# A change to a kernel

A Trainium2 kernel in raw Bass for eight cores. Each change is traced through the code before it is run; then its result is given, and at the end why.

## The inputs

From the reference program:

~~~python
D_MODEL = 1024
BATCH = 2
SEQ = 8192
DEPTH = 1
POOL_WIDTH = D_MODEL // 2
POOL_WINDOWS = (2, 4, 8, 16)
N_POOL_GROUPS = len(POOL_WINDOWS)
POOL_GROUP = POOL_WIDTH // N_POOL_GROUPS
ATTN_WIDTH = D_MODEL // 2
N_HEADS = 4
HEAD_DIM = ATTN_WIDTH // (2 * N_HEADS)
V_DIM = 2 * HEAD_DIM
Q_BLOCK = 128
N_BRANCHES = 2
D_FF = 4 * D_MODEL
IN_WIDTH = POOL_WIDTH + 2 * ATTN_WIDTH + N_HEADS * V_DIM + N_BRANCHES * D_MODEL
EPS = 1e-6
def setup_inputs(seed: int = 0) -> dict:
    key = jax.random.key(seed)
    ks = jax.random.split(key, 20)
    f32 = jnp.float32
    nrm = lambda k, shape, s: (jax.random.normal(k, shape, f32) * s).astype(f32)
    return {
        "x": nrm(ks[0], (BATCH, SEQ, D_MODEL), 1.0),
        "norm1_g": 1.0 + nrm(ks[1], (DEPTH, D_MODEL), 0.05),
        "w_in": nrm(ks[2], (DEPTH, D_MODEL, IN_WIDTH), D_MODEL ** -0.5),
        "gate_b": nrm(ks[3], (DEPTH, N_BRANCHES * D_MODEL), 0.02),
        "pool_w": nrm(ks[4], (DEPTH, N_POOL_GROUPS, POOL_GROUP, POOL_GROUP), POOL_GROUP ** -0.5),
        "pool_scale": 1.0 + nrm(ks[5], (DEPTH, POOL_WIDTH), 0.05),
        "q_norm_g": 1.0 + nrm(ks[6], (DEPTH, HEAD_DIM), 0.05),
        "k_norm_g": 1.0 + nrm(ks[7], (DEPTH, HEAD_DIM), 0.05),
        "lambda_q1": nrm(ks[8], (DEPTH, HEAD_DIM), 0.1),
        "lambda_k1": nrm(ks[9], (DEPTH, HEAD_DIM), 0.1),
        "lambda_q2": nrm(ks[10], (DEPTH, HEAD_DIM), 0.1),
        "lambda_k2": nrm(ks[11], (DEPTH, HEAD_DIM), 0.1),
        "subln_g": 1.0 + nrm(ks[12], (DEPTH, V_DIM), 0.05),
        "w_branch_a": nrm(ks[13], (DEPTH, POOL_WIDTH, D_MODEL), POOL_WIDTH ** -0.5),
        "w_branch_b": nrm(ks[14], (DEPTH, N_HEADS * V_DIM, D_MODEL), (N_HEADS * V_DIM) ** -0.5),
        "w_out": nrm(ks[15], (DEPTH, D_MODEL, D_MODEL), D_MODEL ** -0.5),
        "norm2_g": 1.0 + nrm(ks[16], (DEPTH, D_MODEL), 0.05),
        "w_ff1": nrm(ks[17], (DEPTH, D_MODEL, D_FF), D_MODEL ** -0.5),
        "w_ff2": nrm(ks[18], (DEPTH, D_FF, D_MODEL), D_FF ** -0.5),
    }
~~~

## The kernel

This version passes the check below. Parts that the changes do not touch are left out, as marked.

~~~python
import math
from contextlib import ExitStack
import numpy as np
import concourse.bass as bass
import concourse.mybir as mybir
from concourse.bass_utils import run_bass_kernel_spmd
from concourse.alu_op_type import AluOpType as ALU
F32 = mybir.dt.float32
BF16 = mybir.dt.bfloat16
U8 = mybir.dt.uint8
AF = mybir.ActivationFunctionType
D = 1024
SEQ = 8192
NCORES = 8
SCALE = 0.125
EPS = 1e-6
SLOPES = [2.0 ** (-8.0 * (h + 1) / 4) for h in range(4)]
LAMBDA_INIT = 0.8 - 0.6 * math.exp(-0.3 * 0)
POOL_W = (2, 4, 8, 16)
NG = 16
SCRATCH = 8192
ARENA_BYTES = 212736 + 16384 - SCRATCH
GB = 8256
VS = 130
NPT = 4
LAG = 2
class Job:
    def __init__(self, kind, n, by, **at):
        self.kind = kind
        self.n = n
        self.by = by
        self.at = at
        self.num = None
        self.bank = None
        self.before = None
        self.ev = None
        self.nb = 0
        self.post = None
    def __getitem__(self, k):
        return self.at[k]
def head_order():
    return [(s, h) for s in (3, 2, 1, 0) for h in range(4)]
def make_tiles():
    tiles = []
    for idx, (s, h) in enumerate(head_order()):
        seen = set()
        lst = []
        for d in ([1, 2, 0] if s else [1, 0, 2]) + list(range(3, 4 * s + 4)):
            chunks = [(r, i) for r in ((1, 2, 3, 0) if d == 0 else range(4)) for i in range(max(0, d - 4 * s), 4)]
            for n in range(0, len(chunks), 4):
                four = chunks[n:n + 4]
                opens = set()
                for k, (r, i) in enumerate(four):
                    for c in range(2):
                        if (2 * i + c) // 3 not in seen:
                            seen.add((2 * i + c) // 3)
                            opens.add((k, c))
                lst.append(dict(idx=idx, s=s, h=h, d=d, chunks=four, opens=opens, first=False, last=False,
                                diag=(d == 0 and four[0][0] == 0)))
        lst[0]["first"] = True
        lst[-1]["last"] = True
        tiles += lst
    nd = 0
    for t in tiles:
        t["dn"] = nd
        nd += t["diag"]
    return tiles
def x_set(g):
    return g % 2 if g < 14 else 0
def x_before(g):
    return 14 if g == 15 else g - 2 if g > 1 else None
def x_next(g):
    return 15 if g == 14 else g + 2 if g < 13 else None
TILES = make_tiles()
NT = len(TILES)
STARTS = [i for i, t in enumerate(TILES) if t["first"]]
ENDS = [i for i, t in enumerate(TILES) if t["last"]]
V_BANK = (2, 4, 5, 7)
PV_ORDER = []
for _t in range(NT):
    if not TILES[_t]["diag"]:
        PV_ORDER.append(_t)
    if _t and TILES[_t - 1]["diag"]:
        PV_ORDER.append(_t - 1)
PV_AT = {t: n + 1 for n, t in enumerate(PV_ORDER)}
O_DONE = [[max(PV_AT[i] for i, t in enumerate(TILES) if t["idx"] == idx and min(c[1] for c in t["chunks"]) <= top) for top in (1, 2, 3)] for idx in range(16)]
class Plan:
    def __init__(self):
        self.steps = []
        self.pieces = []
        self.jobs = []
        self.on_bank = [None] * 8
        self.ev_n = {"act": 0, "dve": 0}
        self.rr = 0
        self.attn = True
        self.mix_n = 0
        self.build()
    def add(self, *step):
        self.steps.append(step)
    def project(self):
        add = self.add
        kq = self.pieces
        pend = []
        young, mid, old = [], [], []
        self.chunks = []
        self.stats = []
        self.scaled = []
        summed = {}
        def flush(keep):
            while len(pend) > keep:
                add("fin", pend.pop(0))
        def key(g, h):
            p = len(kq)
            kq.append((g, h))
            add("kq", p)
            pend.append(p)
            flush(1)
        def val(g, r):
            add("v", 4 * g + r)
            flush(0)
        def load(g):
            for c in range(4):
                add("xld", g, c)
        def sq(g, c):
            add("sq", len(self.chunks))
            young.append(len(self.chunks))
            self.chunks.append((g, c))
        def sums(qs):
            for q in qs:
                g, c = self.chunks[q]
                add("rmm", q)
                summed[g] = summed.get(g, 0) + 1
                if summed[g] == (2 if g == "halo" else 4):
                    add("rs", len(self.stats))
                    self.stats.append(g)
        def age():
            sums(old)
            old[:] = mid
            for q in young:
                add("part", q)
            mid[:] = young
            young[:] = []
        def scale(g, kc):
            assert g in self.stats
            add("scale", g, kc)
            self.scaled.append((g, kc))
            if g == "halo":
                if kc == 7:
                    add("hh")
                return
            nxt = x_next(g)
            if nxt is not None and kc % 2 == 1:
                add("xld", nxt, kc // 2)
            if kc == 7:
                add("hs", g)
        load(0)
        add("smalls")
        add("wts")
        add("wld", 0)
        load(1)
        add("wld", 1)
        add("wld", 2)
        add("warm", 64)
        for c in range(4):
            sq(0, c)
            add("warm", 28, c)
            age()
        add("wcast", 0, 0, "act")
        age()
        age()
        age()
        add("warm", 28)
        for c in range(1, 4):
            add("wcast", 0, c, "act")
        for kc in range(8):
            scale(0, kc)
        for c in range(4):
            sq(1, c)
            if c < 3:
                age()
        val(0, 0)
        age()
        age()
        age()
        for r in range(1, 4):
            for kc in (2 * r - 2, 2 * r - 1):
                scale(1, kc)
            val(0, r)
        scale(1, 6)
        scale(1, 7)
        for h in range(4):
            add("wcast", 1, h, "act")
            if h < 3:
                key(0, h)
                age()
        val(1, 0)
        key(0, 3)
        add("wcast", 2, 0, "dve")
        add("wcast", 2, 1, "dve")
        val(1, 1)
        add("wcast", 2, 2, "dve")
        add("wcast", 2, 3, "dve")
        key(1, 0)
        sq(2, 0)
        sq(2, 1)
        age()
        key(0, None)
        sq(2, 2)
        sq(2, 3)
        age()
        val(1, 2)
        age()
        key(1, 1)
        age()
        scale(2, 0)
        key(1, 2)
        scale(2, 1)
        scale(2, 2)
        val(1, 3)
        scale(2, 3)
        scale(2, 4)
        key(1, None)
        scale(2, 5)
        scale(2, 6)
        key(1, 3)
        scale(2, 7)
        add("late_consts")
        early = list(range(9))
        for g in range(2, NG):
            ps = []
            for r in range(4):
                ps += [("v", r), ("k", r)]
            ps += [("k", None)]
            if g == NG - 1:
                ps = [ps[i] for i in (0, 1, 8, 3, 2, 5, 7, 4, 6)]
            sq_at, sc_at = {}, {}
            if g == 2:
                sq_at = {0: [(3, 0), (3, 1)], 1: [(3, 2), (3, 3)], 5: [(4, 0)], 6: [(4, 1)], 7: [(4, 2)], 8: [(4, 3)]}
                sc_at = {4: (3, 2), 5: (3, 2), 6: (3, 2), 7: (3, 2)}
            elif g == 3:
                sq_at = {3 + c: [(5, c)] for c in range(4)}
                sc_at = {2: (4, 1), 3: (4, 2), 4: (4, 1), 5: (4, 2), 6: (4, 1), 7: (4, 1)}
            elif g < 13:
                sq_at = {1 + c: [(g + 2, c)] for c in range(4)}
                sc_at = {1: (g + 1, 2), 2: (g + 1, 1), 3: (g + 1, 2), 4: (g + 1, 1), 5: (g + 1, 1), 6: (g + 1, 1)}
                if g == 6:
                    sq_at.update({6: [("halo", 0)], 7: [("halo", 1)]})
                if g == 7:
                    sc_at.update({7: ("halo", 4), 8: ("halo", 4)})
            elif g == 13:
                sc_at = {1: (14, 2), 2: (14, 1), 3: (14, 2), 4: (14, 1), 5: (14, 1), 6: (14, 1)}
                sq_at = {7: [(15, 0)], 8: [(15, 1)]}
            elif g == 14:
                sq_at = {0: [(15, 2)], 1: [(15, 3)]}
                sc_at = {4: (15, 2), 5: (15, 2), 6: (15, 2), 7: (15, 2)}
            done = {}
            i = 0
            for p in ps:
                if p[0] == "v":
                    val(g, p[1])
                else:
                    key(g, p[1])
                age()
                if i in sc_at:
                    sg, n = sc_at[i]
                    for _ in range(n):
                        scale(sg, done.get(sg, 0))
                        done[sg] = done.get(sg, 0) + 1
                for what in sq_at.get(i, ()):
                    sq(*what)
                if g == 4 and i == 0:
                    add("xld", "halo", 0)
                if g == 3 and i == 0:
                    add("lam")
                if g == NG - 1 and i == 4:
                    add("zero_qz")
                if g == NG - 1 and i == 6:
                    add("qz", 0)
                if g >= 3 and i == 8 and early:
                    add("precast_early", early.pop(0), 4 * g - 1)
                i += 1
        flush(0)
        assert not early and not young and not old and len(self.scaled) == 136
    def start_job(self, j):
        j.num = len(self.jobs)
        self.jobs.append(j)
        if self.attn:
            j.bank = 7
        else:
            j.bank = self.rr
            self.rr = (self.rr + 1) % 8
        j.before = self.on_bank[j.bank]
        self.on_bank[j.bank] = j
    def mm(self, j, k):
        if k == 0:
            self.start_job(j)
        self.add("mm", j, k)
    def evict(self, j):
        if j.kind in ("u", "pm"):
            j.by = "dve" if self.attn else "act"
        j.ev = self.ev_n[j.by]
        self.ev_n[j.by] += 1
        if j.kind == "pm" or j.kind == "u":
            pass
        self.add("ev", j)
    def build(self):
        add = self.add
        self.project()
        add("attention")
        hooks = {}
        fq, prio, fnq, dq = [], [], [], []
        cur = [None, 0]
        pe_ns, ready = [0.0], [0.0]
        tile_no, dq_t, turn = [0], [0], [0]
        order = head_order()
        outq = [(s, hf, blk) for s in (3, 2, 1, 0) for hf in range(2) for blk in range(4)]
        self.outq = outq
        on_n = [0]
        xr_n = [0]
        ring_seq = []
        for s in (3, 2, 1, 0):
            ring_seq += [("fo", n, s) for n in range(8)]
            ring_seq += [("wo", 0, s), ("wo", 1, s)] if s > 1 else [("wu", 0, s)] if s > 0 else []
        self.ring_at = {}
        ring_n = [0, 0, 0]
        ring_user = [None, None, None]
        def at(i, fn):
            hooks.setdefault(i, []).append(fn)
        def ring_next(k):
            if ring_seq:
                what = ring_seq.pop(0)
                ring_n[k] += 1
                self.ring_at[what] = (k, ring_n[k])
                add("ring", k, what, ring_user[k])
        def xk(n):
            return n % 4 if n < 8 else (n - 8) % 6
        self.xk = xk
        def load_xr(n):
            if n < len(outq):
                add("xr", n)
        def flush_dq(n=99):
            while dq and n > 0:
                add("pool", *dq.pop(0))
                n -= 1
                if not dq:
                    dq_t[0] = tile_no[0]
# ... lines 347 to 380 left out
        def lead(j, k):
            if j.kind == "pm":
                flush_dq()
            if k == 0 and j.kind == "out" and j["s"] > 1 and j["hf"] == 0 and j["blk"] == 0:
                add("mix_in", j["s"] - 1, j)
# ... lines 386 to 415 left out
        def lazy_step():
            turn[0] += 1
            if dq and (turn[0] % 2 or not fnq):
                flush_dq(1)
                if tile_no[0] < ENDS[11]:
                    return
            if fnq:
                fnq.pop(0)()
# ... lines 424 to 440 left out
        def fin3(idx, s, h):
            heads_done[s] += 1
            j = Job("tr", 4, "dve", idx=idx, s=s, h=h)
            self.tr_job[idx] = j
            for k in range(4):
                self.mm(j, k)
            self.evict(j)
        def last_step(idx):
            if idx and idx - 1 not in self.tr_job:
                drain_one()
                if idx - 1 not in self.tr_job:
                    drain_one()
            add("head", idx, 10)
        def head_end(idx, s, h):
            def st(n):
                return lambda: add("head", idx, n)
            return [st(n) for n in (1, 2, 3, 4, 50, 52, 7)] + [nop, nop, st(9), lambda: last_step(idx),
                                                                  lambda: prio.append(lambda: fin3(idx, s, h))]
        def nop():
            pass
        for idx, (s, h) in enumerate(order):
            e = ENDS[idx]
            def at_end(idx=idx, s=s, h=h):
                assert not fnq
                fnq.extend(head_end(idx, s, h))
# ... lines 466 to 479 left out
        def J_u(s, g, ring, post=None):
            j = Job("u", 8, "dve", s=s, g=g, ring=ring)
            j.post = post
            return j
        def J_pm(s, g, post=None):
            j = Job("pm", 1, "dve", s=s, g=g)
            j.post = post
            return j
# ... lines 488 to 491 left out
                def more(j, nxt=nxt):
                    if nxt:
                        add("hT", nxt, j)
                        first[nxt].nb = tile_no[0] + 16
                def spill(j, s=s):
                    add("mix_out", s)
# ... lines 498 to 502 left out
        def start_ring():
            for k in range(3):
                ring_next(k)
            for n in range(4):
                load_xr(n)
        at(ENDS[3], start_ring)
        def F3(s, after=None):
            out = []
            for fo in range(9):
                if fo < 8:
                    for br in range(2):
                        j = Job("gate", 8, "act", s=s, fo=fo, br=br)
                        if fo == 7 and br == 1:
                            j.post = after
                        out.append(j)
                if fo > 0:
                    out += [Job("br", 4, "dve", s=s, fo=fo - 1, br=br) for br in range(2)]
            return out
        def F4(s):
            o = [Job("out", 8, "dve", s=s, hf=hf, blk=b) for hf in range(2) for b in range(4)]
            if s != 1:
                return o
            def wu_done(j):
                k, _ = self.ring_at[("wu", 0, 1)]
                ring_user[k] = j
                ring_next(k)
            us = [J_u(0, g, True, wu_done if g == 3 else None) for g in range(4)]
            p_ = [J_pm(0, g) for g in range(4)]
            return [us[0], o[0], o[1], us[1], p_[0], o[2], o[3], us[2], p_[1], o[4], o[5], us[3], p_[2], o[6], o[7], p_[3]]
# ... lines 532 to 578 left out
        def h2(n):
            j = Job("h2", 8, "dve", row=n)
            for k in range(8):
                self.mm(j, k)
            self.evict(j)
            return j
# ... lines 585 to 644 left out
PLAN = Plan()
def build_nc():
    nc = bass.Bass("TRN2", target_bir_lowering=False, dynamic_dma_scratch_size=SCRATCH)
    def din(name, shape):
        return nc.dram_tensor(name, shape, F32, kind="ExternalInput").ap()
# ... lines 650 to 668 left out
    out = nc.dram_tensor("out", [2048, D], F32, kind="ExternalOutput").ap()
    x1s = nc.dram_tensor("x1s", [2048, D], F32, kind="Internal").ap()
    def dbf(name, shape):
        return nc.dram_tensor(name, shape, BF16, kind="Internal").ap()
# ... lines 673 to 682 left out
    with es:
        arena = es.enter_context(nc.sbuf_tensor("arena", [128, ARENA_BYTES], U8))
        psum = es.enter_context(nc.psum_tensor("psum", [128, 4096], F32))
        def sem(name):
            return es.enter_context(nc.semaphore(name))
# ... lines 688 to 706 left out
        y_out = [sem(f"y_out{i}") for i in range(4)]
        warm, ones_ok, wc_a, wc_d = sem("warm"), sem("ones_ok"), sem("wc_a"), sem("wc_d")
        sq_x, part_ok, r_mm, ln_x, rs_x, ht_ok = (sem(n) for n in ("sq_x", "part_ok", "r_mm", "ln_x", "rs_x", "ht_ok"))
        v_mm, v_ok = sem("v_mm"), sem("v_ok")
# ... lines 711 to 718 left out
        def view(off, shape, dt):
            esz = 4 if dt == F32 else 2
            n = 1
            for d_ in shape:
                n *= d_
            v = arena[:, off:off + n * esz].bitcast(dt)
            if len(shape) == 2:
                return v.rearrange("p (a b) -> p a b", b=shape[1])
            if len(shape) == 1:
                return v
            return v.rearrange("p (a b c) -> p a b c", b=shape[1], c=shape[2])
        def bank(i):
            return psum[:, 512 * i:512 * (i + 1)]
        o_ident, o_tri, o_blk, o_small, o_bias = 0, 256, 512, 768, 1280
# ... lines 733 to 736 left out
        small = view(o_small, [128], F32)
        ones = view(o_bias, [128], BF16)
        wt_in, wt_b, wt = view(o_bias + 256, [32], F32), view(o_bias + 384, [32], BF16), view(o_bias + 448, [16], F32)
        R = [KV0 + 4 * GB * i for i in range(4)]
# ... lines 741 to 745 left out
        QT = [view(Q0 + 4096 * s, [4, 512], BF16) for s in range(4)]
# ... lines 747 to 764 left out
        PT = [view(o, [1024], BF16) for o in (T0 + 49280, T0 + 51328, T0 + 53376, T0 + 67584)]
# ... lines 766 to 794 left out
        NP = len(pieces)
# ... lines 796 to 841 left out
        NH = len(PLAN.scaled)
# ... lines 843 to 849 left out
        def wait_ev(e, j):
            e.wait_ge(ev_a if j.by == "act" else ev_d, j.ev + 1)
        def wait_x1(e, s, blk):
            for hf in range(2):
                k, v = x1_at[(s, hf, blk)]
                e.wait_ge(x1_out[k], v)
        def wait_projected(e):
            e.wait_ge(v_ok, 64)
            e.wait_ge(kq_ok, NP)
            e.wait_ge(ht_ok, NH)
# ... lines 860 to 1019 left out
        def act_program(e):
            e.wait_ge(warm, 1)
            e.activation(out=small[:, 93:94], in_=small[:, 92:93], func=AF.Ln)
            for st in PLAN.steps:
                k = st[0]
                if k == "sq":
                    q = st[1]
                    g, c = chunks[q]
# ... lines 1028 to 1036 left out
                elif k == "rs":
# ... lines 1038 to 1041 left out
                    if g != "halo":
                        if g > 0:
                            e.wait_ge(ht_ok, scaled_at[(g - 1, 7)])
                    e.activation(out=row, in_=bank(6)[:, 0:w_], func=AF.Ln, scale=1.0 / D, bias=EPS).then_inc(ln_x, 1)
                    e.wait_ge(ln_x, n + 1)
                    e.activation(out=row, in_=row, func=AF.Exp, scale=-0.5).then_inc(rs_x, 1)
                elif k == "wcast" and st[3] == "act":
                    i, c, _ = st[1:]
                    e.wait_ge(w_in[i][c], 16)
                    e.activation(out=wm[i][:, c, :], in_=stgv[i][:, c, :], func=AF.Copy).then_inc(wc_a, 1)
                elif k == "kq":
                    p = st[1]
                    e.wait_ge(kq_mm, p + 1)
                    if p >= 3:
                        e.wait_ge(ss_mm, p - 2)
                    e.activation(out=sqs[p % 3], in_=bank(p % 3), func=AF.Square).then_inc(sq_ok, 1)
                elif k == "fin":
                    p = st[1]
                    e.wait_ge(ss_mm, p + 1)
                    if p >= 2:
                        e.wait_ge(kq_ok, p - 1)
                    e.activation(out=lnr[p % 2], in_=bank(3 + 4 * (p % 2)), func=AF.Ln, scale=1.0 / 64, bias=EPS).then_inc(ln_k, 1)
                    e.wait_ge(ln_k, p + 1)
                    e.activation(out=lnr[p % 2], in_=lnr[p % 2], func=AF.Exp, scale=-0.5).then_inc(rn_ok, 1)
                elif k == "lam":
                    e.wait_ge(lam_d, 2)
# ... lines 1068 to 1071 left out
                elif k == "qk":
# ... lines 1073 to 1075 left out
                    for hf in range(2):
                        e.wait_ge(sc_mm, 2 * t + hf + 1)
                        e.activation(out=PT[t % NPT][:, 512 * hf:512 * hf + 512], in_=bank(2 * sp + hf),
                                     func=AF.Exp, scale=SCALE, bias=-SLOPES[tl["h"]] * (512 * tl["d"] + 64)).then_inc(exp_ok, 1)
                elif k == "ev" and st[1].by == "act":
                    j = st[1]
                    b = bank(j.bank)
                    e.wait_ge(job_mm, j.num + 1)
                    if j.kind == "gate":
# ... lines 1085 to 1091 left out
                        e.wait_ge(gb_ok, 1)
                        e.activation(out=gts[gi], in_=b, func=AF.Tanh, scale=0.5,
                                     bias=gbv[:, j["br"] * 8 + j["fo"]:j["br"] * 8 + j["fo"] + 1]).then_inc(ev_a, 1)
                    elif j.kind == "u":
# ... lines 1096 to 1098 left out
                    elif j.kind == "pm":
                        g = j["g"]
                        e.wait_ge(job_mm, br_jobs[(j["s"] + 1, 7, 0)].num + 1)
                        e.activation(out=mixed[:, g, :], in_=b, func=AF.Copy, scale=small[:, 24 + g:25 + g]).then_inc(ev_a, 1)
                elif k == "n2stat":
                    n = st[1]
# ... lines 1105 to 1112 left out
                elif k == "ev" and st[1].kind == "f1":
# ... lines 1114 to 1118 left out
                    else:
                        e.wait_ge(job_mm, PLAN.last_side)
                        e.wait_ge(ev_d, PLAN.jobs[PLAN.last_side - 1].ev + 1)
                    e.activation(out=rl[f % 2], in_=bank(j.bank), func=AF.Relu).then_inc(relu_ok, 1)
        def pool_program(e):
            for st in PLAN.steps:
# ... lines 1125 to 1170 left out
        def dve_program(e):
            e.memset(small[:, 92:93], 1.0).then_inc(warm, 1)
            e.memset(ones, 1.0).then_inc(ones_ok, 1)
            for st in PLAN.steps:
                k = st[0]
                if k == "part":
# ... lines 1177 to 1180 left out
                    e.tensor_tensor(out=parts[q % 4], in0=sqx[q % 3][:, 0, :], in1=sqx[q % 3][:, 1, :], op=ALU.add).then_inc(part_ok, 1)
                elif k == "scale":
                    g, kc = st[1:]
                    if kc == 0:
                        e.wait_ge(rs_x, stats.index(g) + 1)
                        if g == 0:
                            e.wait_ge(small_in, 16)
                        elif g != "halo" and g > 1:
                            e.wait_ge(v_mm, 4 * (g - 1))
                            e.wait_ge(kq_mm, kq_last[g - 2])
                            e.wait_ge(hs_out[g % 2], 16 * (g // 2))
                    g1 = small[:, 28 + kc:29 + kc]
                    if g == "halo":
                        e.scalar_tensor_tensor(out=hh[:, kc, :], in0=xh[:, kc, :], scalar=g1, in1=rsh, op0=ALU.mult, op1=ALU.mult).then_inc(ht_ok, 1)
                    else:
                        e.scalar_tensor_tensor(out=hTs[g % 2][:, kc, :], in0=xs[x_set(g)][kc // 2][:, kc % 2, :], scalar=g1, in1=rs_row,
                                               op0=ALU.mult, op1=ALU.mult).then_inc(ht_ok, 1)
                elif k == "wcast" and st[3] == "dve":
                    i, c, _ = st[1:]
                    e.wait_ge(w_in[i][c], 16)
                    e.tensor_copy(out=wm[i][:, c, :], in_=stgv[i][:, c, :]).then_inc(wc_d, 1)
                elif k == "v":
# ... lines 1203 to 1221 left out
                    e.tensor_tensor(out=Vg[g][:, r, :].rearrange("p (h e) -> p h e", e=VS)[:, :, 0:128],
                                    in0=bank(V_BANK[vn] if g == 0 else 4 + vn % 2).rearrange("p (h e) -> p h e", e=128),
                                    in1=wt[:, 4 * r:4 * r + 4].unsqueeze(2).broadcast_to([128, 4, 128]), op=ALU.mult).then_inc(v_ok, 1)
                elif k == "fin":
# ... lines 1226 to 1229 left out
                    if h is None:
                        dst, gc = QT[g // 4][:, :, (g % 4) * 128:(g % 4 + 1) * 128], 36
                        b, ln = (v.rearrange("p (h t) -> p h t", t=128) for v in (bank(p % 3), lnr[p % 2]))
                    else:
                        dst, gc = KTg[g][:, h, :], 37
                        b, ln = bank(p % 3), lnr[p % 2]
                    e.scalar_tensor_tensor(out=dst, in0=b, scalar=small[:, gc:gc + 1], in1=ln, op0=ALU.mult, op1=ALU.mult).then_inc(kq_ok, 1)
                elif k == "lam":
# ... lines 1238 to 1271 left out
                elif k == "o":
# ... lines 1273 to 1276 left out
                    lo, n = ((0, 387), (387, 387), (774, 258))[b_]
                    e.tensor_copy(out=Oflat[:, lo:lo + n], in_=bank(4 + b_)[:, 0:n]).then_inc(o_ok, 1)
                elif k == "head":
                    idx, q = st[1:]
# ... lines 1281 to 1300 left out
                    elif q in (50, 52):
                        if q == 50:
                            e.wait_ge(hd, 9 * idx + 5)
                        for i in (q - 50, q - 49):
                            e.scalar_tensor_tensor(out=tmp[:, i, :], in0=oo[:, i, :], scalar=1.0, in1=oo[:, i, :],
                                                   op0=ALU.mult, op1=ALU.mult, accum_out=small[:, 72 + i:73 + i]).then_inc(hd, 1)
                    elif q == 7:
                        e.wait_ge(hd, 9 * idx + 9)
                        if idx:
                            e.wait_ge(on_ok, 2 * idx)
                        e.tensor_scalar(out=rs, in0=small[:, 72:76], scalar1=1.0 / 128, scalar2=EPS, op0=ALU.mult, op1=ALU.add).then_inc(ms_ok, 1)
                    elif q == 9:
                        e.wait_ge(rs_ok, idx + 1)
                        e.tensor_tensor(out=oo, in0=oo, in1=rs.unsqueeze(2).broadcast_to([128, 4, 128]), op=ALU.mult).then_inc(on_ok, 1)
                    elif q == 10:
                        e.wait_ge(on_ok, 2 * idx + 1)
                        if idx:
                            e.wait_ge(job_mm, PLAN.tr_job[idx - 1].num + 1)
                        e.tensor_tensor(out=on, in0=oo, in1=subgv.unsqueeze(1).broadcast_to([128, 4, 128]), op=ALU.mult).then_inc(on_ok, 1)
                elif k == "half_gb":
                    e.wait_ge(smalls2_in, 48)
                    e.tensor_scalar(out=gbv, in0=gbv, scalar1=0.5, scalar2=None, op0=ALU.mult).then_inc(gb_ok, 1)
                elif k == "pool":
                    j, what, kk, src = st[1:]
                    s, g = j["s"], j["g"]
                    at = pool_at[(j, what, kk)]
                    if what == "halo":
                        if at > 1:
                            e.wait_ge(pool_d, at - 1)
                        else:
                            for hj in halo_jobs:
                                wait_ev(e, hj)
                        e.tensor_copy(out=uT[:, :, 0:16], in_=uh[:, g, 64 * s:64 * s + 64].rearrange("p (i t) -> p i t", t=16)).then_inc(pool_d, 1)
                    elif what == "add":
                        if kk == 1:
                            wait_ev(e, j)
                        e.wait_ge(pool_d, at - 1)
                        cur, dst = sums[src[0]], sums[src[1]]
                        lo = 2 * kk - 1
                        e.tensor_tensor(out=dst[:, :, lo:144], in0=cur[:, :, lo:144], in1=cur[:, :, lo - kk:144 - kk], op=ALU.add).then_inc(pool_d, 1)
                    else:
                        cur = sums[src]
                        e.wait_ge(pool_d, at - 1)
                        if s == 0:
                            e.wait_ge(smalls2_in, 48)
                            e.tensor_tensor(out=cur[:, 0, 16:32], in0=cur[:, 0, 16:32], in1=corrv[:, g, :], op=ALU.mult).then_inc(corr_d, 1)
                            e.wait_ge(corr_d, g + 1)
                        pmj = [pj for pj in pm_order if pj["g"] % 2 == g % 2 and pj.num < ev_pm[(s, g)].num]
                        if pmj:
                            e.wait_ge(job_mm, pmj[-1].num + 1)
                        e.scalar_tensor_tensor(out=pooled[g % 2].rearrange("p (b t) -> p b t", t=128), in0=cur[:, :, 16:144],
                                               scalar=1.0 / POOL_W[g], in1=uT[:, :, 16:144], op0=ALU.mult, op1=ALU.subtract).then_inc(pool_d, 1)
                elif k == "ev" and st[1].by == "dve":
                    j = st[1]
                    b = bank(j.bank)
                    e.wait_ge(job_mm, j.num + 1)
                    if j.kind == "halo":
                        e.tensor_copy(out=uh[:, j["g"], :], in_=b[:, 0:256]).then_inc(ev_d, 1)
                    elif j.kind == "u":
                        if pool_before[(j["s"], j["g"])]:
                            e.wait_ge(pool_d, pool_before[(j["s"], j["g"])])
                        e.tensor_copy(out=uT[:, :, 16:144], in_=b.rearrange("p (b t) -> p b t", t=128)).then_inc(ev_d, 1)
                    elif j.kind == "pm":
                        s, g = j["s"], j["g"]
                        if s != 2 and g == 0:
                            e.wait_ge(mix_out, 16 if s == 1 else 32)
                        e.tensor_scalar(out=mixed[:, g, :], in0=b, scalar1=small[:, 24 + g:25 + g], scalar2=None, op0=ALU.mult).then_inc(ev_d, 1)
                    elif j.kind == "br":
                        fo, br = j["fo"], j["br"]
                        gi = (fo % 2) * 2 + br
                        wait_ev(e, gate_jobs[(j["s"], fo, br)])
                        e.scalar_tensor_tensor(out=gts[gi], in0=gts[gi], scalar=1.0, in1=b, op0=ALU.add, op1=ALU.mult).then_inc(ev_d, 1)
                        if br == 1:
                            wait_ev(e, j)
                            if fo == 0 and j["s"] < 3:
                                e.wait_ge(job_mm, out_jobs[(j["s"] + 1, 1, 3)].num + 1)
                            e.tensor_tensor(out=merged[:, fo, :], in0=gts[gi - 1], in1=gts[gi], op=ALU.add).then_inc(merge_ok, 1)
                    elif j.kind == "out":
                        slot, v = x1_at[(j["s"], j["hf"], j["blk"])]
                        e.wait_ge(xr_in[slot], v)
                        e.scalar_tensor_tensor(out=xr[slot], in0=b, scalar=0.5, in1=xr[slot], op0=ALU.mult, op1=ALU.add).then_inc(ev_d, 1)
                    elif j.kind == "tr":
                        s, h = j["s"], j["h"]
                        if s < 2 and h == 0:
                            e.wait_ge(job_mm, br_jobs[(s + 2, 7, 1)].num + 1)
                        e.tensor_copy(out=onT[:, s % 2, h * 512:(h + 1) * 512], in_=b.bitcast(BF16)[:, 0:512]).then_inc(ev_d, 1)
                    elif j.kind == "h2":
                        n = j["row"]
                        d, blk = (n // 4) % 2, n % 4
                        if n >= 8 and blk == 0:
                            e.wait_ge(job_mm, f1_jobs[(n // 4 - 2, 31)].num + 1)
                        e.tensor_copy(out=h2Ts[d][:, :, blk * 128:(blk + 1) * 128],
                                      in_=b.bitcast(BF16).rearrange("p (k t) -> p k t", t=128)).then_inc(ev_d, 1)
                    elif j.kind == "f1":
                        f = 32 * j["m"] + j["fc"]
                        e.wait_ge(relu_ok, f + 1)
                        if j["fc"] == 0 and j["m"]:
                            e.wait_ge(job_mm, PLAN.f2_jobs[(j["m"] - 1, 3, 1)].num + 1)
                        if f == 0:
                            for kk in range(6):
                                e.wait_ge(x1_out[kk], nx_x1[kk])
                            e.wait_ge(hb2, 4)
                        e.scalar_tensor_tensor(out=aT[:, j["fc"], :], in0=b, scalar=0.0, in1=rl[f % 2], op0=ALU.max, op1=ALU.mult).then_inc(ev_d, 1)
                    elif j.kind == "f2":
                        blk, half = j["blk"], j["half"]
                        e.wait_ge(ost_in[blk % 2], 16 * (2 * j["m"] + blk // 2 + 1))
                        o = ost[blk % 2][:, half * 512:(half + 1) * 512]
                        e.tensor_tensor(out=o, in0=b, in1=o, op=ALU.add).then_inc(ev_d, 1)
                elif k == "n2stat":
                    n = st[1]
                    c = 8 + n % 8
                    e.wait_ge(sq2, n + 1)
                    e.tensor_scalar(out=small[:, c:c + 1], in0=small[:, c:c + 1], scalar1=1.0 / D, scalar2=EPS, op0=ALU.mult, op1=ALU.add).then_inc(ss2, 1)
                elif k == "n2scale":
                    n = st[1]
                    c = 8 + n % 8
                    slot = xn_slot[n]
                    e.wait_ge(rs2, n + 1)
                    if n < 4:
                        e.wait_ge(g2t_in, 16)
                    else:
                        e.wait_ge(g2_in, 16)
                    e.scalar_tensor_tensor(out=hb3[slot], in0=xn[slot], scalar=small[:, c:c + 1], in1=g2t if n < 4 else g2bv,
                                           op0=ALU.mult, op1=ALU.mult).then_inc(hb2, 1)
        corr_d = sem("corr_d")
        pm_order = [j for j in jobs if j.kind == "pm"]
        def pe_program(e):
            for st in PLAN.steps:
                k = st[0]
                if k == "warm":
                    if len(st) > 2:
                        e.wait_ge(x_in[0][st[2]], 16)
                    else:
                        e.wait_ge(ones_ok, 1)
                    for _ in range(st[1]):
                        e.matmul(bank(7)[:, 0:128], lhsT=ones, rhs=ones, start=True, stop=True)
                elif k == "rmm":
                    q = st[1]
                    g, c = chunks[q]
                    e.wait_ge(part_ok, q + 1)
                    if q == 0:
                        e.wait_ge(ones_ok, 1)
                    if c == 0 and stats.index(g):
                        e.wait_ge(ln_x, stats.index(g))
                    if g == "halo":
                        for a in range(2):
                            ins = e.matmul(bank(6)[:, 0:256], lhsT=ones, rhs=parts[q % 4][:, 256 * a:256 * a + 256],
                                           start=(c == 0 and a == 0), stop=(c == 1 and a == 1))
                    else:
                        ins = e.matmul(bank(6), lhsT=ones, rhs=parts[q % 4], start=(c == 0), stop=(c == 3))
                    ins.then_inc(r_mm, 1)
                elif k == "v":
                    vn = st[1]
                    g, r = vn // 4, vn % 4
                    if g == 0:
                        for kc in range(8 if r == 0 else 0):
                            if kc % 2 == 0:
                                e.wait_ge(wc_a, kc // 2 + 1)
                            e.wait_ge(ht_ok, scaled_at[(0, kc)])
                            for rr in range(4):
                                ins = e.matmul(bank(V_BANK[rr]), lhsT=hTs[0][:, kc, rr * 128:(rr + 1) * 128], rhs=wv[:, kc, :], start=(kc == 0), stop=(kc == 7))
                                if kc == 7:
                                    ins.then_inc(v_mm, 1)
                    else:
                        e.wait_ge(v_ok, vn - 1)
                        for kc in range(8):
                            if r == 0:
                                e.wait_ge(ht_ok, scaled_at[(g, kc)])
                            ins = e.matmul(bank(4 + vn % 2), lhsT=hTs[g % 2][:, kc, r * 128:(r + 1) * 128], rhs=wv[:, kc, :], start=(kc == 0), stop=(kc == 7))
                        ins.then_inc(v_mm, 1)
                elif k == "kq":
                    p = st[1]
                    g, h = pieces[p]
                    bi = p % 3
                    e.wait_ge(ht_ok, scaled_at[(g, 7)])
                    if p >= 3:
                        e.wait_ge(kq_ok, p - 2)
                    elif p == 2:
                        e.wait_ge(v_ok, 1)
                    if h is not None:
                        if g == 0:
                            e.wait_ge(wc_a, 5 + h)
                        for kc in range(8):
                            ins = e.matmul(bank(bi), lhsT=wk[:, h, kc, :], rhs=hTs[g % 2][:, kc, :], start=(kc == 0), stop=(kc == 7))
                    else:
                        if g == 0:
                            e.wait_ge(wc_d, 4)
                        for hh in range(4):
                            for kc in range(8):
                                ins = e.matmul(bank(bi)[:, hh * 128:(hh + 1) * 128], lhsT=wq[:, kc, hh * 128:(hh + 1) * 128],
                                               rhs=hTs[g % 2][:, kc, 0:128], start=(kc == 0), stop=(kc == 7))
                    ins.then_inc(kq_mm, 1)
                elif k == "fin":
                    p = st[1]
                    if p == 0:
                        e.wait_ge(cst_in, 16)
                    elif p == 1:
                        e.wait_ge(v_ok, 4)
                    if p >= 2:
                        e.wait_ge(ln_k, p - 1)
                    e.wait_ge(sq_ok, p + 1)
                    e.matmul(bank(3 + 4 * (p % 2)), lhsT=blk64, rhs=sqs[p % 3], start=True, stop=True).then_inc(ss_mm, 1)
                elif k == "qk":
                    t = st[1]
                    tl = TILES[t]
                    s, h, d, idx = tl["s"], tl["h"], tl["d"], tl["idx"]
                    sp = (t + 1) % 2
                    if t == 0:
                        e.wait_ge(kq_ok, NP - 2)
                        e.wait_ge(ln_k, NP - 1)
                    elif t == 1:
                        e.wait_ge(kq_ok, NP)
                    if tl["first"]:
                        e.wait_ge(qz_ok, 2 * idx + 2)
                    for n, (r, i) in enumerate(tl["chunks"]):
                        if t >= 2 and n % 2 == 0:
                            e.wait_ge(exp_ok, 2 * (t - 2) + n // 2 + 1)
                        g = 4 * s + i - d
                        ins = e.matmul(bank(2 * sp + n // 2)[:, 256 * (n % 2):256 * (n % 2) + 256], lhsT=KTg[g][:, h, r * 128:(r + 1) * 128],
                                       rhs=Qz[idx % 2][:, i, :], start=True, stop=True)
                        if n % 2:
                            ins.then_inc(sc_mm, 1)
                elif k == "pv":
                    t = st[1]
                    tl = TILES[t]
                    s, h, d, idx = tl["s"], tl["h"], tl["d"], tl["idx"]
                    if t == 0:
                        e.wait_ge(v_ok, 64)
                    if tl["diag"]:
                        e.wait_ge(tri_ok, tl["dn"] + 1)
                    for n, (r, i) in enumerate(tl["chunks"]):
                        if n % 2 == 0 and not tl["diag"]:
                            e.wait_ge(exp_ok, 2 * t + n // 2 + 1)
                        g = 4 * s + i - d
                        for c in range(2):
                            a = 2 * i + c
                            if (n, c) in tl["opens"] and idx:
                                e.wait_ge(o_ok, 3 * (idx - 1) + a // 3 + 1)
                            ins = e.matmul(bank(4 + a // 3)[:, 129 * (a % 3):129 * (a % 3) + 129], lhsT=PT[t % NPT][:, 256 * n + 128 * c:256 * n + 128 * c + 128],
                                           rhs=Vg[g][:, r, h * VS:h * VS + 129], start=((n, c) in tl["opens"]), stop=tl["last"], skip_group_check=True)
                    ins.then_inc(pv_mm, 1)
                elif k == "mm":
                    j, kk = st[1:]
                    b = bank(j.bank)
                    if kk == 0:
                        if j.before is not None:
                            wait_ev(e, j.before)
                        elif j.num == 0:
                            e.wait_ge(ln_k, NP)
                        elif j.bank < 4:
                            e.wait_ge(exp_ok, 2 * NT)
                        elif j.bank < 7:
                            e.wait_ge(o_ok, 48)
                    last = kk == j.n - 1
                    if j.kind == "halo":
                        if kk == 0:
                            e.wait_ge(wu_in, 16)
                            e.wait_ge(hth_in, 16)
                        ins = e.matmul(b[:, 0:256], lhsT=wu3[:, kk, j["g"] * 128:(j["g"] + 1) * 128], rhs=hTh[:, kk, :], start=(kk == 0), stop=last)
                    elif j.kind == "u":
                        s, g = j["s"], j["g"]
                        if j["ring"]:
                            r, v = PLAN.ring_at[("wu", 0, 1)]
                            w_ = ring[r].rearrange("p (k c) -> p k c", c=512)
                            if kk == 0:
                                e.wait_ge(ring_in[r], 16 * v)
                        else:
                            w_ = wu3
                        if kk == 0:
                            e.wait_ge(hT_in, hT_u[s])
                        ins = e.matmul(b, lhsT=w_[:, kk, g * 128:(g + 1) * 128], rhs=hT3[s][:, :, kk, :], start=(kk == 0), stop=last)
                    elif j.kind == "pm":
                        g = j["g"]
                        e.wait_ge(pool_d, pool_end[(j["s"], g)])
                        e.wait_ge(smalls2_in, 48)
                        ins = e.matmul(b, lhsT=wp[:, g, :], rhs=pooled[g % 2], start=True, stop=True)
                    elif j.kind == "gate":
                        s, fo, br = j["s"], j["fo"], j["br"]
# ... lines 1579 to 1651 left out
def core_rows(c):
    b, j = c // 4, c % 4
    return b, np.concatenate([np.arange(128) + 128 * (4 * m + j) for m in range(16)])
def make_alibi(j):
    p = np.arange(128, dtype=np.float64)[:, None]
    w = np.concatenate([np.exp(np.asarray(SLOPES) * (p - 128 * r)) for r in range(4)], axis=1)
    first = w * np.repeat(np.arange(4) <= j, 4)[None, :]
    return np.ascontiguousarray(np.concatenate([w, first], axis=1), dtype=np.float32)
_NC_CACHE = {}
def kernel(x, norm1_g, w_in, gate_b, pool_w, pool_scale, q_norm_g, k_norm_g,
# ... lines 1662 to 1668 left out
    def cols(v, n):
        return np.ascontiguousarray(f(v).reshape(n, 128).T)
    ident = np.eye(128, dtype=np.float32)
    tri = (np.arange(128)[None, :] >= np.arange(128)[:, None]).astype(np.float32)
    blk = np.kron(np.eye(2, dtype=np.float32), np.ones((64, 64), np.float32))
    cst = np.ascontiguousarray(np.concatenate([ident, tri, blk], axis=1))
    lamrow = np.concatenate([f(lambda_q1)[0], f(lambda_k1)[0], f(lambda_q2)[0], f(lambda_k2)[0]])
    ca = np.ascontiguousarray
    wi = f(w_in)[0]
    def kmaj(w):
        n = w.shape[1]
        return w.reshape(8, 128, n).transpose(1, 0, 2).reshape(128, 8 * n)
# ... lines 1681 to 1687 left out
    shared = {
# ... lines 1689 to 1691 left out
        "smalls": ca(np.concatenate([cols(f(pool_scale)[0], 4), cols(f(norm1_g)[0], 8), np.tile(f(q_norm_g)[0], 2)[:, None], np.tile(f(k_norm_g)[0], 2)[:, None]], axis=1)),
        "g2b": ca(np.tile(f(norm2_g)[0][None, :], (128, 1))),
        "lam": ca(np.tile(lamrow[None, :], (128, 1))),
        "subg": ca(np.tile(f(subln_g)[0][None, :], (128, 1))),
# ... lines 1696 to 1698 left out
    for c in range(NCORES):
# ... lines 1700 to 1708 left out
        for m in range(16):
            q0 = 128 * (4 * m + j)
            if q0 > 0:
                xhalo[m] = x[b, q0 - 16:q0]
        corr = np.ones((4, 16), np.float32)
        if j == 0:
            for g, w in enumerate(POOL_W):
# ... lines 1716 to 1722 left out
        m["corr"] = np.ascontiguousarray(np.tile(corr.reshape(1, 64), (128, 1)))
# ... lines 1724 to 1731 left out
~~~

## The check

Each version is built for the chip and then run in the instruction-level simulator with its race detector on. The run must end, and the outputs must be finite and agree with the reference within bounds. A version can fail by a data race, a semaphore race, a deadlock, NaN or inf, wrong values, a read of memory that it has not written, or a refusal by the build. The simulator fills memory that was never written with NaN and refuses most reads of bytes that still belong to an earlier tile.

## Change 1, to the kernel above

~~~diff
--- before.py
+++ after.py
@@ -174,25 +174,29 @@
             add("wcast", 0, c, "act")
         for kc in range(8):
             scale(0, kc)
-        for c in range(4):
-            sq(1, c)
-            if c < 3:
-                age()
+        sq(1, 0)
+        age()
+        sq(1, 1)
+        age()
+        sq(1, 2)
+        sq(1, 3)
         val(0, 0)
+        add("warm", 28)
+        age()
+        val(0, 1)
         age()
         age()
-        age()
-        for r in range(1, 4):
-            for kc in (2 * r - 2, 2 * r - 1):
-                scale(1, kc)
+        for r in range(2, 4):
             val(0, r)
-        scale(1, 6)
-        scale(1, 7)
-        for h in range(4):
-            add("wcast", 1, h, "act")
-            if h < 3:
-                key(0, h)
-                age()
+        add("wcast", 1, 0, "act")
+        add("wcast", 1, 1, "act")
+        for kc in range(8):
+            scale(1, kc)
+        for h in range(3):
+            key(0, h)
+            if h < 2:
+                add("wcast", 1, h + 2, "act")
+            age()
         val(1, 0)
         key(0, 3)
         add("wcast", 2, 0, "dve")
~~~

### Trace

1. The diff, hunk by hunk (all in `Plan.project`).
 - g=1 squares: the loop of four `sq(1, c)` with three ages becomes `sq, age, sq, age, sq, sq`. Touches `sqx[q % 3]`, `parts[q % 4]`, bank 6, and `sq_x`, `part_ok`, `r_mm`.
 - After `val(0, 0)` a new `add("warm", 28)` is issued: PE, bank 7 columns 0:128, operand `ones`.
 - The three ages after `val(0, 0)` become one age, `val(0, 1)`, two ages, then `val(0, 2)` and `val(0, 3)`.
 - `scale(1, kc)` moves from between the `val` steps to one block after `val(0, 3)` and after two `wcast`s. Touches `hTs[1]`, `ht_ok`, `rs_x`.
 - `wcast(1, 0)` and `wcast(1, 1)` move before the scales; `wcast(1, 2)` and `(1, 3)` follow `key(0, 0)` and `key(0, 1)`. Touches `wc_a`.
 - The key loop runs h = 0..2, with an age after each; `key(0, 3)` stays after `val(1, 0)`.

2. The ages. Chunks of g=0 are q 0..3 and those of g=1 are q 4..7.
 `sq` q4, age: part 4, mid=[4]. `sq` q5, age: old=[4], part 5, mid=[5]. `sq` q6 and q7: young=[6,7].
 After `val(0, 0)` and warm, age: `rmm` 4, old=[5], parts 6 and 7, mid=[6,7]. After `val(0, 1)`, age: `rmm` 5, old=[6,7], mid=[]. Age: `rmm` 6 and 7, the sum reaches 4, `rs` is added, and stats gains 1.
 Does `assert g in self.stats` hold for `scale(1, 0)`? Yes, since `self.stats.append(g)` ran before `val(0, 2)`. Eight scales of g=1 remain, so the closing count of 136 is untouched.

3. Buffers of the squares. `parts[q % 4]` for q 6 and 7 are slots 2 and 3, last read by `rmm` 2 and 3, which stand in the PE stream before `val(0, 0)`. `sqx` slots for q 6 and 7 are 0 and 1, last read by parts 3 and 4, and part 4 is in the DVE stream with nothing ahead of it that needs q7. The exact waits of `sq` and `part` are left out, but no cycle arises from these positions: DVE reaches part 4 and part 5 before any `v` step.

4. Could the bank 6 statistics stall? `rmm` 4 has c == 0 and waits `e.wait_ge(ln_x, stats.index(g))` = 1, set by the g=0 `rs`, long done. The g=1 `rs` waits `ht_ok` for `scaled_at[(0, 7)]`, which is 8; those scales precede on DVE. Then `scale(1, 0)` waits `rs_x` >= 2, and ACT issues that `rs` before the moved `wcast(1, 0)`. No cycle.

5. The moved casts. `wc_a` is 4 after `wm[0]`; the order of `wm[1]` stays c = 0, 1, 2, 3, so the counts are 5, 6, 7, 8. Key h waits `e.wait_ge(wc_a, 5 + h)`.
 ACT's stream: casts 5 and 6, `kq` 0, cast 7, `kq` 1, fin 0, cast 8, `kq` 2, fin 1. PE's key 2 needs 7. ACT reaches cast 7 once `kq_mm` is 1, and key 0 on PE needs only 5. Key 3 needs 8, which ACT reaches after fin 0; fin 0's `ss_mm` 1 comes from PE after key 1. That chain closes without a cycle, and each wait still names the right cast.

6. The new warm step. For g == 0, the r == 0 step on PE runs every matmul of all four V blocks: `for rr in range(4): ... e.matmul(bank(V_BANK[rr]), ...)`, with `V_BANK = (2, 4, 5, 7)`. At kc = 7 each gets `then_inc(v_mm, 1)`, so `v_mm` becomes 4. Steps r = 1..3 on PE run `range(0)`, no matmul.
 Block r = 3 therefore sits finished in bank 7, all 512 columns, from the end of `val(0, 0)` until DVE's `v` step 3 reads it with `in0=bank(V_BANK[vn] if g == 0 ...)`.

7. Does the warm step touch that bank? Its line is `e.matmul(bank(7)[:, 0:128], lhsT=ones, rhs=ones, start=True, stop=True)`. Yes: columns 0:128 of bank 7, which are head 0's 128 values of block 3. Step `("warm", 28)` has length 2, so its only wait is `e.wait_ge(ones_ok, 1)`, met at the start of the kernel. Nothing makes PE wait for `v_ok` >= 4.

8. Could anything make the DVE read come first, or order the two at all? The read's visible producer signal is `v_mm`; its fourth increment belongs to the kc = 7 matmul of bank 7, issued before the warm matmuls. A wait on `v_mm` thus orders the read after the V matmuls and says nothing about the 28 warm ones. The waits of the DVE `v` branch are partly left out, but PE's warm matmuls increment no semaphore, so only a later PE increment could order them.
 On DVE between `v` 0 and `v` 3 stand parts 6 and 7, whose slots' previous readers are `rmm` 2 and 3, ahead of the warm step. The scale that waits `rs_x` >= 2 (downstream of `rmm` 7) now comes after `val(0, 3)`. No printed wait gives DVE knowledge of PE past the warm step.
 In the other direction, the first PE wait guarding bank 7 is `elif p == 1: e.wait_ge(v_ok, 4)` at fin, far later. The old stream had no warm step after `val(0, 0)`, so that guard covered the next bank 7 write. It does not cover this one.

9. What the clash does. The Trainium skill's page on PSUM says a TensorE write and a VectorE access on one bank and quadrant at once is a collision, and that PSUM is to be guarded with semaphores by bank. Here one side is a write to the very columns the other reads.
 Timing makes the damage likely as well: the warm matmuls follow directly on PE, while DVE still has `v` 0, two parts, `v` 1 and `v` 2 to do. Each warm matmul with `start=True` overwrites with 128.0, so block 3 of head 0 in group 0 would become 128 times `wt`: finite and wrong.

10. Remaining places. The later `key(0, 2)` uses bank 2 and waits `elif p == 2: e.wait_ge(v_ok, 1)`, so V block 0 is drained. Fin 0 uses bank 3, outside `V_BANK`. `val(1, 0)` uses bank 4 and waits `v_ok` >= 3, since vn = 4; banks 4 and 5 are evicted by then in order. `hTs[1]`'s first write has no earlier reader. These close.

11. Weighing. No deadlock and no build assertion was found; all operands of the warm step are ones already in use. The one fault is the 28 warm matmuls into bank 7 while V block 3 awaits eviction, unordered against DVE's read. The race detector should report it when the two accesses meet, before any output is compared; wrong values would be the consequence if it did not. The forecast is a data race on PSUM bank 7.

Verdict before the run: it fails with a data race (chance of passing: 3 in 100).

### Result

The version failed with a data race.

~~~text
PsumBankConflict: PSUM bank conflict (core 0): DVE READ(psum) and the earlier PE WRITE(psum) both use PSUM bank 7, partitions 0-31, and nothing orders them: the earlier instruction is PE instruction #263 and engine DVE is only synchronized with PE instructions through #240.
Prior Instruction I-7796 :  PE Matmult out=[dt.float32@psum_set+3584:[[4096, 128], [1, 128]]] in=[dt.bfloat16@arena_set+640:[[110464, 128], [1, 128]], dt.bfloat16@arena_set+640:[[110464, 128], [1, 128]]] start_tensor_calc=True stop_tensor_calc=True tile_size=(128, 128) tile_position=(0, 0) 
Current Instruction I-4888 : DVE TensorTensor out=[dt.bfloat16@arena_set+4760:[[110464, 128], [130, 4], [1, 128]]] in=[dt.float32@psum_set+3584:[[4096, 128], [1, 512]], dt.float32@arena_set+444:[[55232, 128], [1, 4], [0, 128]]] op=AluOpType.mult  update:S[v_ok]++1
~~~

## Trying a fix

Steps 6 to 8 found it: PE #263, I-7796, is a warm matmul in bank 7, and DVE I-4888, V block 3's eviction, knows PE only through #240. The added step needs a bank nobody else holds; bank 0's next use is key 0, also on PE.

~~~diff
--- before.py
+++ after.py
@@ -182,5 +182,5 @@
         sq(1, 3)
         val(0, 0)
-        add("warm", 28)
+        add("warm", 28, None, 0)
         age()
         val(0, 1)
@@ -1433,10 +1433,10 @@
                 k = st[0]
                 if k == "warm":
-                    if len(st) > 2:
+                    if len(st) == 3:
                         e.wait_ge(x_in[0][st[2]], 16)
                     else:
                         e.wait_ge(ones_ok, 1)
                     for _ in range(st[1]):
-                        e.matmul(bank(7)[:, 0:128], lhsT=ones, rhs=ones, start=True, stop=True)
+                        e.matmul(bank(st[3] if len(st) > 3 else 7)[:, 0:128], lhsT=ones, rhs=ones, start=True, stop=True)
                 elif k == "rmm":
                     q = st[1]
~~~

Only the added step moves to bank 0, outside V_BANK and bank 6. Its first readers wait for kq_mm, raised on PE after the warm matmuls, and key 0 opens the bank with start=True. No semaphore count changes, and the other warm steps keep bank 7 and their waits. The remaining risk is the reordered scales and casts against left-out DMA or staging waits; the printed counts close, so passing is likely. Chance of passing: 90 in 100.

The patched version passed the check.

The run confirms, in the simulator, that bank 0 takes the added warm step without a conflict and that the moved scales and casts end with right values; the patched version was not run on a chip. The patch cures the fault: the step's writes leave bank 7, and no wait or order is added. All 28 matmuls stay in place, so nothing of the change is given up.

## Why change 1 failed

The rule, from the message, is that accesses of two engines to the same partitions of one PSUM bank need an order between them. Before the change no extra wait was needed: every printed warm step precedes `val(0, 0)` in PE's order, and the next write of that bank, fin 1, waits `e.wait_ge(v_ok, 4)`.

A chip would be harmed too: the warm data replace columns 0:128 whenever they land before the read, and a hardware collision is possible where the accesses overlap (not run).

The trace in hindsight. The forecast of the trace was right, and steps 6 to 8 decided it. Steps 3 and 8 leaned on the partly left-out `sq`, `part` and `v` waits. "synchronized with PE instructions through #240" settles step 8's doubt. The patched version's pass, with the same moved steps, settles step 3's and bears out the findings of no cycle in steps 4 and 5, in the simulator. The 128 times `wt` result of step 9 is not run. No second fault was named.

To carry over. When a dummy or warm-up matmul is moved or added, check that its PSUM bank holds no result still to be read by another engine at that point in PE's order, or that a wait orders that read before the matmul.
